# A change to a kernel

A Trainium2 kernel in Tile. Each change is traced through the code before it is run; then its result is given, and at the end why.

## The inputs

From the reference program:

~~~python
D_MODEL = 1024
BATCH = 1
SEQ = 512
DEPTH = 1
GRID_W = 64
CTX_LEN = 256
HEAD_DIM = 128
N_Q_HEADS = 4
N_KV_HEADS = 2
Q_PER_KV = N_Q_HEADS // N_KV_HEADS
ATTN_WIDTH = N_Q_HEADS * HEAD_DIM
KV_WIDTH = N_KV_HEADS * HEAD_DIM
AXIS_DIM = HEAD_DIM // 2
ROPE_THETA = 10000.0
Q_BLOCK = 128
CONV_WIDTH = D_MODEL - ATTN_WIDTH
CONV_K = 3
MIX_WIDTH = ATTN_WIDTH + CONV_WIDTH
Q_END = ATTN_WIDTH
K_END = Q_END + KV_WIDTH
KV_END = K_END + KV_WIDTH
CB_END = KV_END + CONV_WIDTH
CC_END = CB_END + CONV_WIDTH
IN_COLS = CC_END + CONV_WIDTH
N_EXPERTS = 32
TOP_K = 4
D_FF = D_MODEL
SWIGLU_LIMIT = 7.0
SWIGLU_ALPHA = 1.702
MOE_BLOCK = 128
N_MOD = 6
NORM_EPS = 1e-6
kernel_name = "hybrid_conv_gqa_moe_prefix_dit_block"
_first_inputs = setup_inputs
_narrow_inputs = setup_inputs
~~~

The reference program's inputs, by name, type and shape:

~~~text
x: float32 [1, 512, 1024]
c: float32 [1, 1024]
ctx: float32 [1, 256, 1024]
c_ctx: float32 [1024]
w_ada: float32 [1, 1024, 6144]
b_ada: float32 [1, 6144]
g_norm1: float32 [1, 1024]
g_norm2: float32 [1, 1024]
w_in: float32 [1, 1024, 2560]
g_q: float32 [1, 128]
g_k: float32 [1, 128]
w_conv: float32 [1, 3, 512]
w_out: float32 [1, 1024, 1024]
w_router: float32 [1, 1024, 32]
b_router: float32 [1, 32]
w_gate_up: float32 [1, 32, 1024, 2048]
b_gate_up: float32 [1, 32, 2048]
w_down: float32 [1, 32, 1024, 1024]
b_down: float32 [1, 32, 1024]
g_final: float32 [1024]
~~~

## The kernel

This version passes the check below. Parts that the changes do not touch are left out, as marked.

~~~python
from contextlib import ExitStack
import numpy as np
import concourse.bass as bass
import concourse.tile as tile
from concourse import mybir
from concourse._compat import with_exitstack
import concourse._compat as _compat
def _warn_once_fixed(msg, *args, **kwargs):
    kwargs.pop("level", None)
_compat.warn_once_per_call_stack = _warn_once_fixed
_compat.log.warn_once_per_call_stack = _warn_once_fixed
try:
    bass.log.warn_once_per_call_stack = _warn_once_fixed
except Exception:
    pass
F32 = mybir.dt.float32
F32R = mybir.dt.float32r
BF16 = mybir.dt.bfloat16
I32 = mybir.dt.int32
U32 = mybir.dt.uint32
AF = mybir.ActivationFunctionType
OP = mybir.AluOpType
AX = mybir.AxisListType
PSUM = bass.MemoryType.PSUM
DRAM = bass.MemoryType.DRAM
ENG = mybir.EngineType
P = 128
D = 1024
KC = D // P
SEQ = 512
NT = SEQ // P
CTX = 256
NC_T = CTX // P
HD = 128
NQ = 4
NKV = 2
NK = (SEQ + CTX) // P
E = 32
TOPK = 4
NOV = 16
LIN = 8.0
EPS = 1e-6
LIMIT = 7.0
ALPHA = 1.702
SCALE = HD ** -0.5
RING = 3
RING2 = 4
RING3 = 1
ROWS_AT = 13
ON_POOL = (6, 8, 10, 12)
BIAS_AT = (26, 37, 41)
HL = 6
PLAN = ("a0 a1 ctx a2 a3 a4 a5 a6 a7 kv0 xa kv1 xb small q0 r0 r1 q1 r2 r3 cc0 cc1 r4 r5 cx0 r6 r7 r8 cx1 r9 r10 r11 cb0 "
        "r12 r13 r14 cb1 r15 w01 w00 w11 w10")
SPREAD = {9: 3, 10: 5}
SPREAD_END = {6: 0, 7: 1, 8: 2, 9: 4, 10: 6, 11: 7}
SAFE = "the value is built on chip from counts and stays in the range"
def raw_ap(t, offset, dims):
    return bass.AP(tensor=t.tensor, offset=t.offset + offset, ap=dims)
@with_exitstack
def dit_block(ctx, tc, x, c, cx, c_ctx, w_ada, b_ada, g_norm1, g_norm2, w_in, g_q, g_k, w_conv, w_out,
# ... lines 62 to 64 left out
    V, S, G, T, DQ = nc.vector, nc.scalar, nc.gpsimd, nc.tensor, nc.sync
    cst = ctx.enter_context(tc.tile_pool(name="cst", bufs=1))
    ringp = ctx.enter_context(tc.tile_pool(name="ring", bufs=RING))
    hlp = ctx.enter_context(tc.tile_pool(name="hl", bufs=HL))
    xp = ctx.enter_context(tc.tile_pool(name="xp", bufs=1))
    psA = ctx.enter_context(tc.tile_pool(name="psA", bufs=1, space=PSUM))
    psT = ctx.enter_context(tc.tile_pool(name="psT", bufs=1, space=PSUM))
    dram = ctx.enter_context(tc.tile_pool(name="dram", bufs=1, space=DRAM))
    ctx.enter_context(tc.manual_schedule())
    def pair(tag):
        return psA.tile([P, 2, 512], F32, name=tag)
    def bank(tag=None):
        state["bank"] += 1
        return psT.tile([P, 512], F32, name=tag or "TV"[state["bank"] % 2])
    def flat(ap):
        return ap.rearrange("p a b -> p (a b)")
    plan, chunks = [], {}
    state = {"next": 0, "ring": [ringp] * RING, "slot": 0, "bank": 0, "summed": False, "late": 0}
    def add(key, ap, shape):
        plan.append((key, ap, shape))
    def fetch():
        i = state["next"]
        if i >= len(plan):
            return
        key, ap, shape = plan[i]
        if key[0] == "sum" and not state["summed"]:
            state["late"] += 1
            return
        state["next"] += 1
        if callable(ap):
            ap()
            fetch()
            return
        pool = state["ring"][state["slot"] % len(state["ring"])]
        state["slot"] += 1
        t = pool.tile([P, 2048], F32, name="raw")
        if key[0] == "sum":
            ap = ACC[ap * P:(ap + 1) * P, :]
        if key[0] == "rows":
            ap = H2[ap * 2 * P:(ap + 1) * 2 * P, :].rearrange("(t p) d -> p t d", p=P)
        DQ.dma_start(t[:, 0:shape[0]] if len(shape) == 1 else t.rearrange("p (a b) -> p a b", a=shape[0]), ap)
        chunks[key] = t
    def split(key, into=None, eng=V):
        t = chunks.pop(key)
        res = []
        for h in range(2):
            src = t[:, h * 1024:(h + 1) * 1024]
            if into is None:
                hi = hlp.tile([P, 1024], F32R, name="hi")
                lo = hlp.tile([P, 1024], F32R, name="lo")
            else:
                hi, lo = into[:, 2 * h, :], into[:, 2 * h + 1, :]
            S.activation(hi, src, AF.Copy)
            eng.tensor_sub(lo, src, hi)
            res.append((hi, lo))
        fetch()
        return res
    def mm3(o, lh, ll, rh, rl, start, stop):
        T.matmul(o, lh, rh, start=start, stop=False)
        T.matmul(o, lh, rl, start=False, stop=False)
        T.matmul(o, ll, rh, start=False, stop=stop)
    ident = cst.tile([P, P], F32)
    iota = cst.tile([P, P], F32)
    rank = cst.tile([P, NT, E], F32)
    tokp1 = cst.tile([P, NT], F32)
    p513 = cst.tile([P, 1], F32)
    ones_bf = cst.tile([P, P], BF16)
    ones_f = cst.tile([P, P], F32)
    spread = cst.tile([E, 2 * E + 2], F32)
    Ej = cst.tile([P, NT * TOPK, E], F32)
    rk = cst.tile([P, NT * TOPK], F32)
    gates = cst.tile([P, NT * TOPK], F32)
    Mk = cst.tile([P, NT, E], BF16)
    mcol = cst.tile([P, 16], F32)
    front, early = ExitStack(), ExitStack()
    ep = early.enter_context(tc.tile_pool(name="ep", bufs=1, side="right"))
    fp = front.enter_context(tc.tile_pool(name="fp", bufs=1))
    t4 = front.enter_context(tc.tile_pool(name="t4", bufs=3))
    crows = fp.tile([16, P], F32, name="crows", tag="oh")
    DQ.dma_start(crows[0:8, :], c.rearrange("b (k n) -> (b k) n", n=P))
    S.dma_start(crows[8:16, :], c_ctx.rearrange("(k n) -> k n", n=P))
    rows = fp.tile([64, P], F32, name="rows")
    S.dma_start(rows[0:8, :], g_norm1.rearrange("b (k n) -> (b k) n", n=P))
    S.dma_start(rows[8:24, :], raw_ap(b_ada, 0, [[P, 16], [1, P]]))
    S.dma_start(rows[24:36, :], raw_ap(w_conv, 0, [[P, 12], [1, P]]))
    S.dma_start(rows[36:44, :], g_norm2.rearrange("b (k n) -> (b k) n", n=P))
    ada_w, inp, F2 = 6 * D, w_in.shape[2], 2 * D
    xs = {}
    rg = ep.tile([P, 768], F32, name="rg")
    rope_t = rg[:, 0:512].rearrange("p (t c a f) -> p t c a f", t=NT, c=2, a=2)
    gqk = rg[:, 512:768].rearrange("p (a d) -> p a d", a=2)
    wr = fp.tile([P, KC, E], F32)
    br = fp.tile([P, E], F32)
    def load_ctx():
        t = fp.tile([P, NC_T, D], F32, name="ctx_t", tag="s8a")
        xs["ctx"] = t
        for i in range(NC_T):
            DQ.dma_start(t[:, i, :], cx[0, i * P:(i + 1) * P, :])
    def load_x(i0):
        if i0 == 0:
            xs["x"] = fp.tile([P, NT, D], F32, name="x_t", tag="s16x")
        for i in range(i0, i0 + 2):
            DQ.dma_start(xs["x"][:, i, :], x[0, i * P:(i + 1) * P, :])
    def load_small():
        DQ.dma_start(rg[:, 0:512], rope.rearrange("p t c a f -> p (t c a f)"))
        DQ.dma_start(gqk[:, 0, :], raw_ap(g_q, 0, [[0, P], [1, P]]))
        DQ.dma_start(gqk[:, 1, :], raw_ap(g_k, 0, [[0, P], [1, P]]))
        DQ.dma_start(wr, raw_ap(w_router, 0, [[E, P], [P * E, KC], [1, E]]))
        DQ.dma_start(br, raw_ap(b_router, 0, [[0, P], [1, E]]))
    def add_in(name, col, h):
        add((name, h), raw_ap(w_in, h * 4 * P * inp + col, [[inp, P], [P * inp, 4], [1, 512]]), [4, 512])
    def add_rest(*ids):
        for i in ids:
            hf, k = divmod(i, KC)
            add(("rest", i), raw_ap(w_ada, k * P * ada_w + 2048 + hf * 2048, [[ada_w, P], [1, 2048]]), [2048])
    def add_wo(n, h):
        add(("wo", n, h), raw_ap(w_out, h * 4 * P * D + n * 512, [[D, P], [P * D, 4], [1, 512]]), [4, 512])
    cols_of = {"kv": 512, "q": 0, "cc": 1536, "cx": 2048, "cb": 1024}
    for item in PLAN.split():
        if item in ("ctx", "xa", "xb", "small"):
            add(item, {"ctx": load_ctx, "xa": lambda: load_x(0), "xb": lambda: load_x(2), "small": load_small}[item],
                None)
        elif item[0] == "a":
            k = int(item[1:])
            add(("ada", k), raw_ap(w_ada, k * P * ada_w, [[ada_w, P], [1, 2048]]), [2048])
        elif item[0] == "r":
            add_rest(int(item[1:]))
        elif item[0] == "w":
            add_wo(int(item[1]), int(item[2]))
        else:
            add_in(item[:-1], cols_of[item[:-1]], int(item[-1]))
    def add_rows(e, s):
        i = e * 12 + s - ROWS_AT
        if i in (0, 1):
            add(("rows", i), i, [2, D])
    for e in range(E):
        for h in range(2):
            for j in range(4):
                add(("gu", e, h, j),
                    raw_ap(w_gate_up, e * D * F2 + (j // 2) * 4 * P * F2 + (j % 2) * D + h * 512,
                           [[F2, P], [P * F2, 4], [1, 512]]), [4, 512])
                add_rows(e, 4 * h + j)
        for j in range(4):
            add(("dn", e, j), raw_ap(w_down, e * D * D + j * 2 * P * D, [[D, P], [P * D, 2], [1, D]]), [2, D])
            add_rows(e, 8 + j)
    add("gain", raw_ap(g_final, 0, [[0, P], [1, D]]), [D])
    for t in range(NT):
        add(("sum", t), t, [D])
    for _ in range(RING):
        fetch()
    warm = fp.tile([P, 1], F32)
    V.memset(warm, 0.0)
    S.activation(warm, warm, AF.Sigmoid)
    jp = t4.tile([P, P], I32, name="jp", tag="t4")
    G.iota(jp, pattern=[[1, P]], base=0, channel_multiplier=-1)
    V.tensor_scalar(ident, jp, 0.0, None, op0=OP.is_equal)
    tp = bank()
    T.transpose(tp[:, 0:16], crows, ident[0:16, 0:16])
    upper = fp.tile([P, P], BF16)
    V.tensor_scalar(upper, jp, 0.0, None, op0=OP.is_gt)
    V.memset(spread, 1.0)
    V.tensor_scalar(spread[:, 0:E], jp[0:E, 0:E], 0.0, None, op0=OP.is_gt)
    V.tensor_scalar(spread[:, E:2 * E], jp[0:E, 0:E], 0.0, None, op0=OP.is_equal)
    G.iota(iota, pattern=[[1, P]], base=0, channel_multiplier=0, allow_small_or_imprecise_dtypes=True)
    G.iota(tokp1, pattern=[[P, NT]], base=1, channel_multiplier=1, allow_small_or_imprecise_dtypes=True)
    G.iota(p513, pattern=[[0, 1]], base=SEQ + 1, channel_multiplier=1, allow_small_or_imprecise_dtypes=True)
    G.memset(ones_bf, 1.0)
    G.memset(ones_f, 1.0)
    def rnorm(name, ssq, n, width):
        hx = fp.tile([P, n], F32, name=name + "_h")
        y = fp.tile([P, n], F32, name=name + "_r")
        t = fp.tile([P, n], F32, name=name + "_t")
        newton(y, hx, t, ssq, n, width)
        return y
    def newton(*args):
        for _ in newton_steps(*args):
            pass
    def newton_steps(y, hx, t, ssq, n, width):
        V.tensor_scalar(hx, ssq, -0.5 / width, -0.5 * EPS, op0=OP.mult, op1=OP.add)
        yield
        V.tensor_scalar(t.bitcast(I32), hx.bitcast(I32), 1, None, op0=OP.logical_shift_right)
        yield
        V.tensor_scalar(y.bitcast(I32), t.bitcast(I32), -1.0, float(0x5F3759DF + 0x3FC00000), op0=OP.mult, op1=OP.add)
        yield
        for _ in range(3):
            if n == 1:
                V.scalar_tensor_tensor(t, y, hx, y, op0=OP.mult, op1=OP.mult)
            else:
                V.tensor_mul(t, y, y)
                yield
                V.tensor_mul(t, t, hx)
            yield
            V.scalar_tensor_tensor(y, t, 1.5, y, op0=OP.add, op1=OP.mult)
            yield
    ccol = fp.tile([P, 16], F32)
    V.tensor_copy(ccol, tp[:, 0:16])
    sg = fp.tile([P, 16], F32)
    S.activation(sg, ccol, AF.Sigmoid)
    sl = fp.tile([P, 2, KC], F32)
    V.tensor_mul(flat(sl), ccol, sg)
    c4 = fp.tile([P, KC, 4], F32R, name="c4", tag="e0")
    c4f = fp.tile([P, KC, 4], F32, name="c4f", tag="e1")
    slp = sl.rearrange("p a k -> p k a")
    V.tensor_copy(c4[:, :, 0:2], slp)
    V.tensor_sub(c4[:, :, 2:4], slp, c4[:, :, 0:2])
    G.memset(c4f, 0.0)
    G.tensor_copy(c4f[:, :, 0:2], slp)
    ssq = {"c": fp.tile([P, NC_T], F32, name="ssq_c"), "x": fp.tile([P, NT], F32, name="ssq_x")}
    def square(key, src, i):
        j = t4.tile([P, D], F32, name="t4")
        S.activation(j, src[:, i, :], AF.Square, accum_out=ssq[key][:, i:i + 1])
    ad = [pair("S"), pair("J")]
    for k in range(KC):
        raw = chunks.pop(("ada", k))
        def whole(h):
            for n in range(2):
                T.matmul(ad[h][0:4, n, :], c4f[:, k, :], raw[:, h * 1024 + n * 512:h * 1024 + n * 512 + 512],
                         start=k == 0, stop=k == KC - 1)
        if k == 3:
            whole(0)
        else:
            hi = hlp.tile([P, 1024], F32R, name="hi")
            lo = hlp.tile([P, 1024], F32R, name="lo")
            S.activation(hi, raw[:, 0:1024], AF.Copy)
            V.tensor_sub(lo, raw[:, 0:1024], hi)
        whole(1)
        if k != 3:
            for w, last in ((hi, False), (lo, True)):
                for n in range(2):
                    T.matmul(ad[0][0:4, n, :], c4[:, k, :], w[:, n * 512:(n + 1) * 512],
                             start=(k == 0 and not last), stop=(k == KC - 1 and last))
        fetch()
        if k == 3:
# ... lines 298 to 304 left out
            cols = fp.tile([P, 44], F32)
            V.tensor_copy(cols, tp[:, 0:44])
    ctxt = xs["ctx"]
    mod4 = ep.tile([4, 2 * D], F32, name="mod4", tag="s8d")
# ... lines 309 to 314 left out
    m4 = fp.tile([P, 16, 4], F32)
    V.tensor_copy(flat(m4), tp[:, 0:64])
    mod = fp.tile([P, 2, 16], F32)
# ... lines 318 to 321 left out
    hT = [(fp, ep)[i].tile([P, KC, SEQ], F32R, name=f"hT{i}", tag=f"s16h{i}") for i in range(2)]
    hcT = [ep.tile([P, KC, CTX], F32R, name=f"hcT{i}", tag=("s8b", "s8d")[i]) for i in range(2)]
    vrow = ep.tile([P, NK, 256], F32, name="vrow")
    def turn(src, n, cond, dst, k0):
        w = n * P
        per = 512 // w
        p_ = bank()
        h32 = t4.tile([P, 512], F32, name="t4")
# ... lines 330 to 340 left out
    def proj_rows(tag, hs, toks, w, between=None):
        a = pair(tag)
        for k in range(KC):
            hi, lo = w[k // 2]
            sl_ = slice((k % 2) * 512, (k % 2) * 512 + 512)
            for n, t in enumerate(toks):
                ts_ = slice(t * P, (t + 1) * P)
                mm3(a[:, n, :], hs[0][:, k, ts_], hs[1][:, k, ts_], hi[:, sl_], lo[:, sl_], k == 0, k == KC - 1)
            if between:
                between(k)
        return a
    tabs = {}
    def make_tabs(g):
        t_ = fp.tile([P, 2, NT, P], F32, name="tabs", tag=f"mix{1 - g}")
        for cs in range(2):
            for t in range(NT):
                G.tensor_tensor(t_[:, cs, t, :].rearrange("p (h d f) -> p h d f", h=2, d=2),
                                gqk[:, g, :].rearrange("p (h d f) -> p h d f", h=2, d=2),
                                rope_t[:, t, cs, :, None, :].to_broadcast([P, 2, 2, 32]), op=OP.mult)
        tabs[g] = t_
    ssk = fp.tile([P, NK * NKV], F32)
    ssqh = fp.tile([P, NT * NQ], F32)
    def head_ss(dst, a, lo_, nh):
        sq = t4.tile([P, 2, nh, HD], F32, name="t4")
        S.activation(sq.rearrange("p a h d -> p a (h d)"), a[:, :, lo_:lo_ + nh * HD], AF.Square)
        V.tensor_reduce(dst, sq.rearrange("p a h d -> p (a h) d"), axis=AX.X, op=OP.add)
    def rope_pair(dst, a, lo_, nh, g, t0):
        src = a[:, :, lo_:lo_ + nh * HD]
        ca = t4.tile([P, 2, nh * HD], F32, name="t4")
        sb = t4.tile([P, 2, nh * HD], F32, name="t4")
        for dst_, cs in ((ca, 0), (sb, 1)):
            V.tensor_tensor(dst_.rearrange("p a (h d) -> p a h d", h=nh), src.rearrange("p a (h d) -> p a h d", h=nh),
                            tabs[g][:, cs, t0:t0 + 2, None, :].to_broadcast([P, 2, nh, HD]), op=OP.mult)
        cv = ca.rearrange("p a (h d f) -> p (a h) d f", d=2, f=32)
        sv = sb.rearrange("p a (h d f) -> p (a h) d f", d=2, f=32)
        dv = dst.rearrange("p a (h d f) -> p (a h) d f", d=2, f=32)
        V.tensor_sub(dv[:, :, 0, :], cv[:, :, 0, :], sv[:, :, 1, :])
        V.tensor_add(dv[:, :, 1, :], cv[:, :, 1, :], sv[:, :, 0, :])
    def kv_out(a, t0):
        kd = krow[:, t0:t0 + 2, :]
        if t0 < NT:
            rope_pair(kd, a, 0, NKV, 1, t0)
        else:
            V.tensor_tensor(kd.rearrange("p a (h d) -> p a h d", h=NKV),
                            a[:, :, 0:256].rearrange("p a (h d) -> p a h d", h=NKV),
                            gqk[:, 1, None, None, :].to_broadcast([P, 2, NKV, HD]), op=OP.mult)
        S.activation(vrow[:, t0:t0 + 2, :], a[:, :, 256:512], AF.Copy)
        head_ss(ssk[:, t0 * NKV:(t0 + 2) * NKV], a, 0, NKV)
    def k_norm():
        r = rnorm("rk", ssk, NK * NKV, HD)
        k3 = krow.rearrange("p a (h d) -> p (a h) d", h=NKV)
        V.tensor_tensor(k3, k3, r[:, :, None].to_broadcast([P, NK * NKV, HD]), op=OP.mult)
    def q_out(a, t0):
        rope_pair(qrow[:, t0:t0 + 2, :], a, 0, NQ, 0, t0)
        head_ss(ssqh[:, t0 * NQ:(t0 + 2) * NQ], a, 0, NQ)
    def rest(*ids):
        for i in ids:
            hf, k = divmod(i, KC)
            t = chunks.pop(("rest", i))
            v = acc[:, hf * 2048:(hf + 1) * 2048]
            if i < 8:
                V.scalar_tensor_tensor(v, t, sl[:, 0, k:k + 1], v, op0=OP.mult, op1=OP.add)
            else:
                S.activation(t, t, AF.Copy, scale=sl[:, 0, k:k + 1])
                G.tensor_add(v, v, t)
            fetch()
# ... lines 407 to 421 left out
    AHEAD = 2
    def turn_ahead(k):
        if 0 <= k < KC:
            turn(xt, NT, 0, hT, k)
# ... lines 426 to 428 left out
    krow = ep.tile([P, NK, 256], F32, name="krow", tag="s8b")
    kv_out(a, NT)
    a = a2
    acc = fp.tile([P, 4 * D], F32, name="acc", tag="s16x")
    G.memset(acc, 0.0)
    DQ.dma_start(acc[0:1, :], raw_ap(b_ada, 2 * D, [[4 * D, 1], [1, 4 * D]]))
    make_tabs(0)
    rest(0, 1)
# ... lines 437 to 440 left out
    qrow = fp.tile([P, NT, 512], F32, name="qrow", tag="s8a")
# ... lines 442 to 449 left out
    qk = ep.tile([P, NQ * SEQ + NKV * NK * P], F32, name="qk")
    qT = qk[:, 0:4 * SEQ].rearrange("p (h t) -> p h t", h=NQ)
    kT = qk[:, 4 * SEQ:4 * SEQ + 2 * NK * P].rearrange("p (h t) -> p h t", h=NKV)
    ccf = ep.tile([P, 4, SEQ], F32, name="ccf", tag="s8d")
    ccs, cvl, yx = None, None, None
    def turn_k(t0):
        p_ = bank()
        for h in range(NKV):
            for i in range(2):
                T.transpose(p_[:, (2 * h + i) * P:(2 * h + i + 1) * P], krow[:, t0 + i, h * HD:(h + 1) * HD], ident)
        S.activation(kT[:, :, t0 * P:(t0 + 2) * P], p_.rearrange("p (h t) -> p h t", h=NKV), AF.Copy)
    def turn_q(t):
        p_ = bank()
        for h in range(NQ):
            T.transpose(p_[:, h * P:(h + 1) * P], qrow[:, t, h * HD:(h + 1) * HD], ident)
        S.activation(qT[:, :, t * P:(t + 1) * P], p_.rearrange("p (h t) -> p h t", h=NQ), AF.Copy)
    jobs = {}
    def conv_job(w, m):
        if m % 2 == 0:
            jobs["J"] = pair("J")
        o = jobs["J"][:, m % 2, :]
        for k in range(KC):
            hi, lo = w[k // 2]
            sl_ = slice((k % 2) * 512 + m * P, (k % 2) * 512 + (m + 1) * P)
            mm3(o, hi[:, sl_], lo[:, sl_], hT[0][:, k, :], hT[1][:, k, :], k == 0, k == KC - 1)
        return o
    def conv(m):
        u, y = ccf[:, m, :], yx[:, m // 2, m % 2 * 512:m % 2 * 512 + 512]
        cw = [cols[:, 24 + 4 * j + m:25 + 4 * j + m] for j in range(3)]
        S.activation(y, u, AF.Copy, scale=cw[1])
        V.scalar_tensor_tensor(y[:, 1:], u[:, :SEQ - 1], cw[0], y[:, 1:], op0=OP.mult, op1=OP.add)
        V.scalar_tensor_tensor(y[:, :SEQ - 1], u[:, 1:], cw[2], y[:, :SEQ - 1], op0=OP.mult, op1=OP.add)
    def gated(o, m):
        y = yx[:, m // 2, m % 2 * 512:m % 2 * 512 + 512]
        V.tensor_mul(y, o, y)
        S.activation(ccs[:, m, :], y, AF.Copy)
        V.tensor_sub(cvl[:, m, :], y, ccs[:, m, :])
    units = [(h, t) for t in range(NT) for h in range(NQ)]
    prob, stat, PT, mix, pv = {}, {}, {}, {}, {}
    def scores(u):
        h, t = units[u]
        av = flat(pair("S"))
        T.matmul(av[:, 0:512], qT[:, h, t * P:(t + 1) * P], kT[:, h // 2, 0:512], start=True, stop=True)
        T.matmul(av[:, 512:768], qT[:, h, t * P:(t + 1) * P], kT[:, h // 2, 512:768], start=True, stop=True)
        st = t4.tile([P, 4], F32, name="st", tag="st")
        V.tensor_reduce(st[:, 0:1], av[:, 0:768], axis=AX.X, op=OP.max)
        i = t * NQ + h
        V.tensor_scalar(st[:, 2:3], st[:, 0:1], rq[:, i:i + 1], -1.0, op0=OP.mult, op1=OP.mult)
        pr = ep.tile([P, 768], F32, name="pr", tag="rg")
        S.activation(pr, av[:, 0:768], AF.Exp, bias=st[:, 2:3], scale=rq[:, i:i + 1], accum_out=st[:, 3:4])
        prob[u], stat[u] = pr, st
    def norm_p(u):
        st, pr = stat.pop(u), prob[u]
        V.reciprocal(st[:, 3:4], st[:, 3:4])
        S.activation(pr, pr, AF.Copy, scale=st[:, 3:4])
    def turn_p(u):
        pr = prob.pop(u)
        p_ = flat(pair("R"))
        for i in range(NK):
            T.transpose(p_[:, i * P:(i + 1) * P], pr[:, i * P:(i + 1) * P], ident)
        PT[u] = xp.tile([P, NK, P], F32, name="PT", tag=("xh", "xl")[u % 2])
        S.activation(flat(PT[u]), p_[:, 0:768], AF.Copy)
    def values(u):
        h, t = units[u]
        pt = PT.pop(u)
        if h == 0:
            pv[t] = bank("V")
        for i in range(NK):
            T.matmul(pv[t][:, h * P:(h + 1) * P], vrow[:, i, (h // 2) * HD:(h // 2 + 1) * HD], pt[:, i, :],
                     start=i == 0, stop=i == NK - 1)
        if h == NQ - 1:
            p_ = pv.pop(t)
            mix[t] = fp.tile([P, 2, NQ * P], F32R, name="mix", tag=f"mix{t % 2}")
            S.activation(mix[t][:, 0, :], p_, AF.Copy)
            V.tensor_sub(mix[t][:, 1, :], p_, mix[t][:, 0, :])
    def spread_rows(i):
        d = acc[:, i * 512:(i + 1) * 512]
        p_ = bank("T")
        T.matmul(p_, ones_f, d, start=True, stop=True)
        S.activation(d, p_, AF.Copy)
    gt1, sh2, sc2, gt2 = (acc[:, i * D:(i + 1) * D] for i in range(4))
    crow = fp.tile([P, E], F32, name="crow", tag="e1")
    ssw = fp.tile([P, E], F32, name="ssw", tag="e0")
    def router_consts(part):
        p_ = bank("T")
        if part:
            T.matmul(p_[:, 0:E], ones_f, ssw, start=True, stop=True)
            V.tensor_add(crow, p_[:, 0:E], br)
            return
        for i in range(16):
            T.matmul(p_[:, 32 * i:32 * i + 32], acc[:, D + i * P:D + (i + 1) * P], ones_f[:, 0:32], start=True, stop=True)
        V.tensor_copy(mcol, p_[:, 0:512:32])
        V.scalar_tensor_tensor(mcol[:, 8:16], mcol[:, 8:16], 1.0, cols[:, 36:44], op0=OP.add, op1=OP.mult)
        sw = t4.tile([P, KC, E], F32, name="t4")
        V.tensor_tensor(sw, wr, mcol[:, 0:8, None].to_broadcast([P, KC, E]), op=OP.mult)
        V.tensor_reduce(ssw, sw.rearrange("p k e -> p e k"), axis=AX.X, op=OP.add)
        V.tensor_tensor(wr, wr, mcol[:, 8:16, None].to_broadcast([P, KC, E]), op=OP.mult)
    def out_job(t, o, n, part):
        ts_ = slice(t * P, (t + 1) * P)
        for k in (range(4, 8), range(4))[part]:
            hi, lo = wo[n][k // 4][k // 2 % 2]
            sl_ = slice((k % 2) * 512, (k % 2) * 512 + 512)
            if k < NQ:
                lh, ll = mix[t][:, 0, k * P:(k + 1) * P], mix[t][:, 1, k * P:(k + 1) * P]
            else:
                lh, ll = ccs[:, k - NQ, ts_], cvl[:, k - NQ, ts_]
            mm3(o[:, n, :], lh, ll, hi[:, sl_], lo[:, sl_], k == 4, k == 3)
    ss2 = fp.tile([P, NT, 2], F32)
    def residual(n, t, o):
        xv = x1[:, t, n * 512:(n + 1) * 512]
        tm = t4.tile([P, 512], F32, name="t4")
        V.tensor_tensor(tm, o[:, n, :], gt1[:, n * 512:(n + 1) * 512], op=OP.mult)
        V.tensor_add(xv, xv, tm)
    def square2(n, t):
        j = t4.tile([P, 512], F32, name="t4")
        S.activation(j, x1[:, t, n * 512:(n + 1) * 512], AF.Square, accum_out=ss2[:, t, n:n + 1])
    H2 = dram.tile([SEQ + P, D], F32, name="H2")
    ACC = dram.tile([SEQ + P, D], F32, name="ACC")
    pbs, r2s = {}, {}
    m8 = fp.tile([P, NT, 8], F32)
    i8 = fp.tile([P, NT, 8], U32)
    ix = fp.tile([P, NT, TOPK], F32)
    gsum = fp.tile([P, NT], F32)
    ssum = fp.tile([P, NT], F32)
    pick = fp.tile([P, NT, 2], F32)
    onehot = fp.tile([P, NT, P], F32, name="onehot", tag="oh")
    tabA = fp.tile([64, P], F32, name="tabA", tag="rows")
    def turn_x1(t, n, pa=None):
        if pa is None:
            pa = bank("T")
        for k in range(4):
            T.transpose(pa[:, k * P:(k + 1) * P], x1[:, t, (4 * n + k) * P:(4 * n + k + 1) * P], ident)
        S.activation(x1T[:, n * 512:(n + 1) * 512], pa, AF.Copy)
    def logits_of(t, tag, eng=V):
        pb = pbs[t] = bank(tag)
        for k in range(KC):
            T.matmul(pb[0:E, 0:P], wr[:, k, :], x1T[:, k * P:(k + 1) * P], start=k == 0, stop=k == KC - 1)
        if eng is S:
            S.activation(scr[0:E, 0:P], pb[0:E, 0:P], AF.Copy)
        else:
            V.tensor_copy(scr[0:E, 0:P], pb[0:E, 0:P])
    def inv_rms(t):
        V.tensor_add(ssum[:, t:t + 1], ss2[:, t, 0:1], ss2[:, t, 1:2])
        r2s[t] = rnorm(f"n2{t}", ssum[:, t:t + 1], 1, D)
    def rank_a(t):
        pb = pbs[t]
        js = slice(t * TOPK, (t + 1) * TOPK)
        lg = t4.tile([P, E], F32, name="lg", tag="lg", bufs=1)
        T.transpose(pb[:, 128:128 + E], scr[0:E, 0:P], ident[0:E, 0:E])
        V.scalar_tensor_tensor(lg, pb[:, 128:128 + E], r2s[t], crow, op0=OP.mult, op1=OP.add)
        if "lg" in dbg:
            DQ.dma_start(dbg["lg"][t * P:(t + 1) * P, :], lg)
        V.max(m8[:, t, :], lg)
        V.max_index(i8[:, t, :], m8[:, t, :], lg)
        V.tensor_copy(ix[:, t, :], i8[:, t, 0:TOPK])
        V.tensor_tensor(Ej[:, js, :], iota[:, None, 0:E].to_broadcast([P, TOPK, E]),
                        ix[:, t, :, None].to_broadcast([P, TOPK, E]), op=OP.is_equal)
        with nc.allow_low_precision(reason="sums of one-hot rows are 0 or 1"):
            V.tensor_reduce(Mk[:, t, :], Ej[:, js, :].rearrange("p j e -> p e j"), axis=AX.X, op=OP.add)
    def rank_b(t):
        pb = pbs[t]
        js = slice(t * TOPK, (t + 1) * TOPK)
        pc = pb[:, 160:160 + E]
        T.matmul(pc, upper, Mk[:, t, :], start=True, stop=t == 0)
        for t2 in range(t):
            T.matmul(pc, ones_bf, Mk[:, t2, :], start=False, stop=t2 == t - 1)
# ... lines 616 to 621 left out
        S.activation(gates[:, js], gates[:, js], AF.Exp, accum_out=gsum[:, t:t + 1])
    def first_expert(t, gp, halves=(0, 1)):
        for k in range(4 * halves[0], 4 * halves[-1] + 4):
            T.matmul(gp[k // 4][:, (k % 4) * P:(k % 4 + 1) * P], x1[:, t, k * P:(k + 1) * P], onehot[:, t, :],
                     start=t == 0 and k % 4 == 0, stop=t == NT - 1 and k % 4 == 3, skip_group_check=True)
    def slots(t):
        pb = pbs[t]
        js = slice(t * TOPK, (t + 1) * TOPK)
        V.reciprocal(gsum[:, t:t + 1], gsum[:, t:t + 1])
        V.tensor_scalar(gates[:, js], gates[:, js], gsum[:, t:t + 1], None, op0=OP.mult)
        jk = scr[:, P:2 * P].rearrange("p (j e) -> p j e", j=TOPK)
        V.tensor_tensor(jk, Ej[:, js, :], pb[:, None, 160:160 + E].to_broadcast([P, TOPK, E]), op=OP.mult)
        V.tensor_reduce(rk[:, js], jk, axis=AX.X, op=OP.add)
        vt = scr[:, 2 * P:4 * P].rearrange("p (j a e) -> p j a e", j=TOPK, a=2)
        V.tensor_scalar(vt[:, :, 0, :], Ej[:, js, :], tokp1[:, t:t + 1], None, op0=OP.mult)
        V.tensor_tensor(vt[:, :, 1, :], Ej[:, js, :], gates[:, js, None].to_broadcast([P, TOPK, E]), op=OP.mult)
        for j in range(TOPK):
            V.tensor_scalar(scr[:, (4 + j) * P:(5 + j) * P], iota, rk[:, t * TOPK + j:t * TOPK + j + 1], None,
                            op0=OP.is_equal)
    def slots_sum(t):
        pb = pbs[t]
        vt = scr[:, 2 * P:4 * P].rearrange("p (j a e) -> p j a e", j=TOPK, a=2)
        for j in range(TOPK):
            T.matmul(pb[0:2 * E, 256:384], vt[:, j].rearrange("p a e -> p (a e)"), scr[:, (4 + j) * P:(5 + j) * P],
                     start=j == 0, stop=j == TOPK - 1)
        if t == 0:
            V.tensor_copy(tabA, pb[0:2 * E, 256:384])
        else:
            V.tensor_add(tabA, tabA, pb[0:2 * E, 256:384])
    def second_norm(t):
        h2 = t4.tile([P, D], F32, name="t4")
        S.activation(h2, x1[:, t, :], AF.Copy, scale=r2s[t])
        G.tensor_mul(h2, h2, sc2)
        G.tensor_add(h2, h2, sh2)
        G.dma_start(H2[t * P:(t + 1) * P, :], h2)
    steps = [("gu", e, h, j) if h < 2 else ("dn", e, j) for e in range(E) for h in range(3) for j in range(4)]
    parts = {}
    def ahead(i, eng=V):
        if i < len(steps):
            parts[i] = split(steps[i], eng=eng)
    S.activation(warm, warm, AF.Exp)
    o = conv_job(w, 0)
    S.activation(ccf[:, 0, :], o, AF.Copy)
    turn_k(4)
    turn_k(0)
    q_out(a2, 2)
    rq = rnorm("rq", ssqh, NT * NQ, HD)
    V.tensor_scalar(rq, rq, SCALE, None, op0=OP.mult)
    o = conv_job(w, 1)
    S.activation(ccf[:, 1, :], o, AF.Copy)
    turn_k(2)
    for t in range(NT):
        turn_q(t)
    rest(5)
    w2 = split(("cx", 0))
    wo = {0: [None, None], 1: [None, None]}
    zero = t4.tile([P, D], F32, name="t4")
    G.memset(zero, 0.0)
    G.dma_start(H2[SEQ:SEQ + P, :], zero)
    G.dma_start(ACC[SEQ:SEQ + P, :], zero)
    for s in range(16):
        scores(s)
        if s >= 13 and s % 2 == 1:
            rank_a((s - 13) // 2)
        if s >= 12 and s % 2 == 0:
            turn_x1((s - 12) // 2, 0)
        norm_p(s)
        if s == 0:
            rest(6)
        if s == 1:
            w2 += split(("cx", 1))
        if s == 3:
            w = split(("cb", 0))
        if s == 5:
            w += split(("cb", 1))
        if s == 7:
            wo[0][1] = split(("wo", 0, 1))
        if s == 9:
            wo[0][0] = split(("wo", 0, 0))
        if s == 10:
            hx = ep.tile([P, 4, 1024], F32R, name="hx", tag="s16h1")
            wo[1][1] = split(("wo", 1, 1), hx)
            wo[1][0] = split(("wo", 1, 0))
        if s < 2:
            o = conv_job(w, 2 + s)
            S.activation(ccf[:, 2 + s, :], o, AF.Copy)
            rest(*((7, 8), (9,))[s])
        elif s < 6:
            o = conv_job(w2, s - 2)
            V.tensor_mul(ccf[:, s - 2, :], o, ccf[:, s - 2, :])
            rest(*((10, 11), (12,), (13,), (14,))[s - 2])
            if s == 2:
                yx = fp.tile([P, 2, D], F32, name="yx", tag="s8a")
            conv(s - 2)
        elif s < 10:
            m = s - 6
            if m == 0:
                ccs = ep.tile([P, 4, SEQ], F32R, name="ccs", tag="s8d")
                cvl = ep.tile([P, 4, SEQ], F32R, name="cvl", tag="s8b")
            o = conv_job(w, m)
            gated(o, m)
            if s == 6:
                rest(15)
            if s == 8:
                router_consts(0)
            if s == 9:
                x1 = fp.tile([P, NT, D], F32, name="x1", tag="s16h0")
                for t in range(NT):
                    G.dma_start(x1[:, t, :], x[0, t * P:(t + 1) * P, :])
                G.dma_start(yx[:, 1, :], raw_ap(g_norm2, 0, [[0, P], [1, D]]))
        else:
            t, n = divmod(s - 10, 2)
            if n == 0:
                jobs["J"] = pair("J")
            o = jobs["J"]
            out_job(t, o, n, 0)
            if n == 0 and t > 0:
                turn_x1(t - 1, 1)
                inv_rms(t - 1)
            if n == 1 and t > 0:
                rank_b(t - 1)
                slots(t - 1)
            out_job(t, o, n, 1)
            residual(n, t, o)
            if n == 0 and t > 0:
                logits_of(t - 1, "T")
                second_norm(t - 1)
            if n == 1 and t > 0:
                slots_sum(t - 1)
            if n == 1:
                x1T, scr = yx[:, 1, :], yx[:, 0, :]
                DQ.dma_start(ACC[t * P:(t + 1) * P, :], x1[:, t, :])
        if s in SPREAD:
            spread_rows(SPREAD[s])
        if s > 0:
            values(s - 1)
        if s == 8:
            router_consts(1)
        turn_p(s)
        if s in SPREAD_END:
            spread_rows(SPREAD_END[s])
        if s >= 10:
            square2(n, t)
        if s == 11:
            V.scalar_tensor_tensor(sc2, sc2, 1.0, yx[:, 1, :], op0=OP.add, op1=OP.mult)
    t = NT - 1
    o, o2 = pair("S"), pair("R")
    out_job(t, o, 0, 0)
    turn_x1(t - 1, 0)
    values(15)
    out_job(t, o2, 1, 0)
    ahead(0)
    early.close()
    right = ExitStack()
    rp2 = right.enter_context(tc.tile_pool(name="rp2", bufs=RING2, reuse_waits="tile", side="right"))
    m1 = right.enter_context(tc.tile_pool(name="m1", bufs=1, reuse_waits="tile", side="right"))
    state["ring"] = [ringp] + [rp2] * RING2 + [ringp] * (RING - 1)
    state["slot"] = 1
    bias = m1.tile([P, D], F32R, name="bias")
    braw = m1.tile([P, D], F32, name="y", bufs=2)
    gt2r = m1.tile([P, D], F32, name="gt2r")
    fetch()
    for q in range(4):
        DQ.dma_start(braw[q * E:(q + 1) * E, :], b_gate_up[0, :, (q // 2) * D:(q // 2 + 1) * D])
    for _ in range(RING2 - 1):
        fetch()
    turn_x1(t - 1, 1)
    inv_rms(t - 1)
    out_job(t, o, 0, 1)
    logits_of(t - 1, "T")
    residual(0, t, o)
    square2(0, t)
    ahead(1, G)
    out_job(t, o2, 1, 1)
    turn_x1(t, 0, pair("S")[:, 0, :])
    residual(1, t, o2)
    gp = [pair("J")[:, 0, :], pair("R")[:, 0, :]]
    first_expert(0, gp, (0,))
    turn_x1(t, 1, bank("V"))
    square2(1, t)
    DQ.dma_start(ACC[t * P:(t + 1) * P, :], x1[:, t, :])
    rank_a(t - 1)
    first_expert(0, gp, (1,))
    S.activation(gt2r, gt2, AF.Copy)
    inv_rms(t)
    logits_of(t, "V", S)
    ahead(2, G)
    rank_b(t - 1)
    first_expert(1, gp, (0,))
    rank_a(t)
    first_expert(1, gp, (1,))
    first_expert(2, gp)
    rank_b(t)
    slots(t - 1)
    first_expert(t, gp)
    xh0 = xp.tile([P, KC, P], F32R, name="xh")
    xl0 = xp.tile([P, KC, P], F32R, name="xl")
    xf = [t4.tile([P, 4, P], F32, name="t4") for _ in range(2)]
    for k in range(4):
        S.activation(xf[0][:, k, :], gp[0][:, k * P:(k + 1) * P], AF.Identity, scale=mcol[:, 8 + k:9 + k],
                     bias=mcol[:, k:k + 1])
    for k in range(4):
# ... lines 824 to 834 left out
    def products(i, between=None):
        e, s = divmod(i, 12)
        prt = parts.pop(i)
        if s < 8:
            h, j = divmod(s, 4)
# ... lines 840 to 850 left out
            if j == 3:
                T.matmul(a[:, 0, :], selr[:, 0, e:e + 1].to_broadcast([P, P]),
                         bias[:, h * 512:(h + 1) * 512], start=False, stop=True)
            if j >= 3:
                T.matmul(a[:, n, :], selr[:, n, e:e + 1].to_broadcast([P, P]),
                         bias[:, h * 512:(h + 1) * 512], start=False, stop=True)
        else:
            j = s - 8
# ... lines 859 to 882 left out
    def slot_table(pool, name, src, n):
        p_ = bank()
        T.transpose(p_[:, 0:2 * n], src, ident[0:2 * n, 0:2 * n])
        tb = cst.tile([P, 2 * n], F32, name=name + "_t")
        V.tensor_copy(tb, p_[:, 0:2 * n])
        ad_ = pool.tile([P, n], F32, name=name + "_a")
        V.tensor_scalar(ad_, tb[:, 0:n], 0.0, p513, op0=OP.is_equal, op1=OP.mult)
        idx = cst.tile([P, n], I32, name=name + "_i")
        V.scalar_tensor_tensor(idx, tb[:, 0:n], -1.0, ad_, op0=OP.add, op1=OP.add)
        return idx, tb[:, n:2 * n], tb[:, 0:n]
    selr = m1.tile([P, 2, E], F32R, name="selr")
    sgn = m1.tile([P, 1], F32, name="sgn")
    col = m1.tile([P, 2], F32, name="col")
    def biases():
        bhi = m1.tile([P, D], F32R, name="y", bufs=2)
        sel = t4.tile([P, 2, E], F32, name="t4")
# ... lines 899 to 907 left out
        V.scalar_tensor_tensor(bias, bhi, sgn, braw, op0=OP.mult, op1=OP.add)
    def biases_down(part):
        if part == 0:
            state["bd"] = m1.tile([P, D], F32, name="y", bufs=2)
            for q in range(4):
                G.dma_start(state["bd"][q * E:(q + 1) * E, :], b_down[0])
            ge = m2.tile([P, NT * TOPK, E], F32, name="ge", tag="back")
# ... lines 915 to 921 left out
            state["ge"] = ge
        elif part == 1:
            p_ = bank()
            for t in range(NT):
# ... lines 926 to 929 left out
        else:
            bhi = m1.tile([P, D], F32R, name="y", bufs=2)
            S.activation(bhi, state["bd"], AF.Copy)
            V.scalar_tensor_tensor(biasd, bhi, sgn, state["bd"], op0=OP.mult, op1=OP.add)
    def count_blocks(part):
        if part == 0:
# ... lines 936 to 938 left out
            nb = state["nb"] = m1.tile([E, 4], F32, name="nb")
# ... lines 940 to 944 left out
        p_ = bank()
        T.matmul(p_[:, 0:2 * E + 2], state["nb"][:, 0:1].to_broadcast([E, P]), spread, start=True, stop=True)
        V.tensor_copy(pblk, p_[:, 0:2 * E + 2])
        V.tensor_copy(nov, pblk[0:1, 2 * E:2 * E + 2])
    nov = cst.tile([1, 2], I32)
    pblk = cst.tile([P, 2 * E + 2], F32)
# ... lines 951 to 970 left out
    m2 = left.enter_context(tc.tile_pool(name="m2", bufs=1, reuse_waits="tile"))
    biasd = m2.tile([P, D], F32R, name="biasd")
    gall = m2.tile([P, SEQ], F32R, name="gall")
    def gather(e):
        t = m1.tile([P, D], F32, name="xg")
        G.indirect_dma_start(out=t, out_offset=None, in_=H2[:, :],
                             in_offset=bass.IndirectOffsetOnAxis(ap=idx[:, e:e + 1], axis=0))
        xg[e] = t
    def turn_x(e):
        xh = xp.tile([P, KC, P], F32R, name="xh")
        xl = xp.tile([P, KC, P], F32R, name="xl")
        t = xg.pop(e)
        for hf in range(2):
            p_ = bank()
# ... lines 985 to 991 left out
    def spots(e):
        oh = m1.tile([P, NT, 2, P], F32R, name="oh", tag="xg")
        for i in range(2):
            for t in range(NT):
                G.tensor_scalar(oh[:, t, i, :], iota, rank[:, t, e + i:e + i + 1], None, op0=OP.is_equal)
        state["oh"] = oh
        for i, pool in enumerate((xp, m3)):
            xT[e + i] = (pool.tile([P, KC, P], F32R, name="xh"), pool.tile([P, KC, P], F32R, name="xl"))
    def collect(e, k0):
        p_ = bank().rearrange("p (k i n) -> p k i n", k=2, i=2)
        for k in range(2):
            c_ = slice((k0 + k) * P, (k0 + k + 1) * P)
            for t in range(NT):
                for part in range(2):
                    T.matmul(p_[:, k].rearrange("p i n -> p (i n)"), rows2[:, t, part, c_],
                             state["oh"][:, t].rearrange("p i n -> p (i n)"),
                             start=t == 0 and part == 0, stop=t == NT - 1 and part == 1)
        for i in range(2):
            xh, xl = xT[e + i]
            S.activation(xh[:, k0:k0 + 2, :], p_[:, :, i, :], AF.Copy)
            V.tensor_sub(xl[:, k0:k0 + 2, :], p_[:, :, i, :], xh[:, k0:k0 + 2, :])
    KSILU = float(LIMIT * ALPHA / (1.0 + np.exp(-LIMIT * ALPHA)))
    def swiglu(pool, src):
        sg_ = pool.tile([P, 512], F32, name="sg")
        S.activation(sg_, src[:, 0, :], AF.Silu, scale=ALPHA)
        lm = pool.tile([P, 512], F32, name="lm")
        V.tensor_scalar(lm, src[:, 1, :], LIMIT + 1.0, 1.0 - LIMIT, op0=OP.min, op1=OP.max)
        V.scalar_tensor_tensor(sg_, sg_, KSILU, lm, op0=OP.min, op1=OP.mult)
        return sg_
    def turn_a(e, h):
        t = act.pop((e, h))
        p_ = pair("J")[:, 0, :] if e == E - 1 else bank()
        for k in range(4):
            T.transpose(p_[:, k * P:(k + 1) * P], t[:, k * P:(k + 1) * P], ident)
        ah = m2.tile([P, 4, P], F32R, name="ah", bufs=2)
        al = m2.tile([P, 4, P], F32R, name="al", bufs=2)
        S.activation(flat(ah), p_, AF.Copy)
        V.tensor_sub(flat(al), p_, flat(ah))
        aT[e, h] = (ah, al)
    def scatter(y, ix_):
        G.indirect_dma_start(out=ACC[:, :], out_offset=bass.IndirectOffsetOnAxis(ap=ix_, axis=0),
                             in_=y, in_offset=None, compute_op=OP.add)
    G.tensor_scalar(gsl, gsl, 1.0 / ALPHA, None, op0=OP.mult)
    def weigh(y, a, g):
        for n in range(2):
            S.activation(y[:, n * 512:(n + 1) * 512], a[n], AF.Copy, scale=g)
        G.tensor_mul(y, y, gt2r)
    def overflow():
        ov = ExitStack()
        op_ = ov.enter_context(tc.tile_pool(name="op", bufs=1, reuse_waits="tile"))
        nv = nc.values_load(nov[0:1, 0:1], min_val=0, max_val=NOV, skip_runtime_bounds_check_because=SAFE)
        eti = op_.tile([1, NOV], I32, name="eti")
        with tc.If(nv > 0):
            n = NT * TOPK
            blk = op_.tile([P, 4, n], F32, name="blk")
# ... lines 1047 to 1050 left out
            rin = op_.tile([P, n], F32, name="rin")
            V.scalar_tensor_tensor(rin, blk[:, 0, :], -float(P), rk, op0=OP.mult, op1=OP.add)
            pe = op_.tile([P, n, E], F32, name="pe")
# ... lines 1054 to 1059 left out
            for i in range(n):
                vt = op_.tile([P, 2, NOV], F32, name="vt", bufs=2)
# ... lines 1062 to 1065 left out
                R = op_.tile([P, P], F32, name="R", bufs=2)
                V.tensor_scalar(R, iota, rin[:, i:i + 1], None, op0=OP.is_equal)
                T.matmul(p_[0:2 * NOV, 0:P], flat(vt), R, start=i == 0, stop=i == n - 1)
            tbo = op_.tile([2 * NOV, P], F32, name="tbo")
# ... lines 1070 to 1077 left out
            w1 = op_.tile([1, NOV, E], F32, name="w1")
            w2 = op_.tile([1, NOV, E], F32, name="w2")
# ... lines 1080 to 1083 left out
            et = op_.tile([1, NOV], F32, name="et")
            V.tensor_reduce(et, w1, axis=AX.X, op=OP.add)
            V.tensor_copy(eti, et)
            with tc.For_i(0, nv, 1):
                ev = nc.values_load(eti[0:1, 0:1], engines=[ENG.Pool], min_val=0, max_val=E - 1,
                                    skip_runtime_bounds_check_because=SAFE)
                t = op_.tile([P, D], F32, name="xo")
                G.indirect_dma_start(out=t, out_offset=None, in_=H2[:, :],
                                     in_offset=bass.IndirectOffsetOnAxis(ap=ixo[:, 0:1], axis=0))
                xf = op_.tile([P, KC, P], F32, name="xf")
# ... lines 1094 to 1099 left out
                bt = op_.tile([1, 2 * D], F32, name="bt")
                G.dma_start(bt, b_gate_up[0, bass.ds(ev, 1), :])
                V.tensor_scalar(bt[:, D:2 * D], bt[:, D:2 * D], 1.0, None, op0=OP.add)
                af = op_.tile([P, KC, P], F32, name="af")
                for h in range(2):
                    a = pair("J")
                    for j in range(4):
                        m, k0 = j % 2, j // 2 * 4
                        wt = op_.tile([P, 4, 512], F32, name="wt")
# ... lines 1109 to 1113 left out
                    for m in range(2):
                        T.matmul(a[:, m, :], ones_f[0:1, :], bt[:, m * D + h * 512:m * D + h * 512 + 512],
                                 start=False, stop=True)
                    sw = swiglu(op_, a)
                    p_ = bank()
# ... lines 1119 to 1122 left out
                for j in range(4):
                    wt = op_.tile([P, 2, D], F32, name="wt")
# ... lines 1125 to 1130 left out
                y = op_.tile([P, D], F32, name="xo")
                weigh(y, (a[:, 0, :], a[:, 1, :]), gto[:, 0:1])
                scatter(y, ixo[:, 0:1])
                for tab, dt in ((ixo, I32), (gto, F32), (eti, I32)):
                    tm = op_.tile([tab.shape[0], NOV - 1], dt, name="shift", bufs=2)
# ... lines 1136 to 1138 left out
    fin = m2.tile([P, 16], F32, name="fin")
    outs, yy = [], []
    halves = [slice(n * 512, (n + 1) * 512) for n in range(2)]
    def last_rows(n, c_):
        y = m1.tile([P, 512], F32, name="y", bufs=2)
        yh = m2.tile([P, 512], F32R, name="ah", bufs=2)
        yl = m2.tile([P, 512], F32R, name="al", bufs=2)
        V.scalar_tensor_tensor(y, dn[E - 1][n], gsl[:, E - 1:E], gt2r[:, c_], op0=OP.mult, op1=OP.mult)
        S.activation(yh, y, AF.Copy)
        yy.append((y, yh, yl))
    def bias_out(t):
        for n in range(2):
            T.matmul(outs[t][n], gall[:, t * P:(t + 1) * P], biasd[:, n * 512:(n + 1) * 512], start=True, stop=False)
    for i in range(3, len(steps)):
        e, s = divmod(i, 12)
        def prepare():
            if s == 9:
                turn_a(e, 1)
            ahead(i + 2, G if i + 2 in ON_POOL else V)
            if i + 2 - ROWS_AT in (0, 1):
                q = i + 2 - ROWS_AT
                src = chunks.pop(("rows", q))
                for t in range(2):
                    v = src[:, t * D:(t + 1) * D]
                    S.activation(rows2[:, 2 * q + t, 0, :], v, AF.Copy)
                    V.tensor_sub(rows2[:, 2 * q + t, 1, :], v, rows2[:, 2 * q + t, 0, :])
                fetch()
# ... lines 1166 to 1169 left out
        if s == 3 or s == 7:
            act[e, s // 4] = swiglu(m2, gu.pop((e, s // 4)))
        if s == 5:
            turn_a(e, 0)
# ... lines 1174 to 1180 left out
        if s == 4 and e == E - 1:
            back = m2.tile([P, NT, P], F32R, name="back")
# ... lines 1183 to 1189 left out
        if s == 11 and e < E - 1:
            y = m1.tile([P, D], F32, name="y", bufs=2)
            weigh(y, dn.pop(e), gsl[:, e:e + 1])
            scatter(y, idx[:, e:e + 1])
            if e == E - 2:
                state["summed"] = True
                for _ in range(state["late"]):
                    fetch()
# ... lines 1198 to 1202 left out
        if i == 6:
            overflow()
            m3 = left.enter_context(tc.tile_pool(name="m3", bufs=1, reuse_waits="tile"))
            rows2 = m3.tile([P, NT, 2, D], F32R, name="rows2")
            rp3 = left.enter_context(tc.tile_pool(name="rp3", bufs=RING3, reuse_waits="tile"))
# ... lines 1208 to 1212 left out
    junk = m1.tile([P, D], F32, name="junk", tag="xg")
    gain = chunks.pop("gain")[:, 0:D]
    for y, yh, yl in yy:
        V.tensor_sub(yl, y, yh)
    for t in range(NT):
# ... lines 1218 to 1220 left out
        for n, (y, yh, yl) in enumerate(yy):
            if t == 0:
                T.matmul(outs[t][n], back[:, t, :].bitcast(F32), y, start=False, stop=True)
            else:
                T.matmul(outs[t][n], back[:, t, :], yh, start=False, stop=False)
                T.matmul(outs[t][n], back[:, t, :], yl, start=False, stop=True)
    zs = [chunks.pop(("sum", t)) for t in range(NT)]
    def plus(t):
        for n, c_ in enumerate(halves):
            V.tensor_add(zs[t][:, c_], zs[t][:, c_], outs[t][n])
            S.activation(junk[:, c_], zs[t][:, c_], AF.Square, accum_out=fsq[:, n, t:t + 1])
            yield
    fsq = m2.tile([P, 2, NT], F32, name="fsq")
    def scaled(t0, n):
        V.tensor_add(fin[:, t0:t0 + n], fsq[:, 0, t0:t0 + n], fsq[:, 1, t0:t0 + n])
        yield
        yield from newton_steps(fin[:, 4 + t0:4 + t0 + n], fin[:, 8 + t0:8 + t0 + n], fin[:, 12 + t0:12 + t0 + n],
                                fin[:, t0:t0 + n], n, D)
    def finish(t):
        z, r = zs[t], fin[:, 4 + t:5 + t]
        ways = [slice(D, 2 * D)] if t else [slice(D, D + 512), slice(D + 512, 2 * D)]
        for w in ways:
            if t < 3:
                S.activation(z[:, w], z[:, w], AF.Copy, scale=r)
            else:
                V.scalar_tensor_tensor(z[:, w], z[:, 0:D], r, gain, op0=OP.mult, op1=OP.mult)
            DQ.dma_start(out[0, t * P:(t + 1) * P, w.start - D:w.stop - D], z[:, w])
    def in_turn(*gens):
        gens = list(gens)
        while gens:
            for g in list(gens):
                if next(g, gens) is gens:
                    gens.remove(g)
    def later(n, gen):
        for _ in range(n):
            yield
        yield from gen
# ... lines 1258 to 1265 left out
_INS = ["x", "c", "ctx", "c_ctx", "w_ada", "b_ada", "g_norm1", "g_norm2", "w_in", "g_q", "g_k", "w_conv", "w_out",
        "w_router", "b_router", "w_gate_up", "b_gate_up", "w_down", "b_down", "g_final"]
def rope_table():
    grid_w, axis_dim = 64, HD // 2
    t = np.arange(SEQ)
    inv = np.power(np.float32(10000.0), -np.arange(0, axis_dim, 2, dtype=np.float32) / np.float32(axis_dim))
    ang = np.stack([(t // grid_w).astype(np.float32)[:, None] * inv, (t % grid_w).astype(np.float32)[:, None] * inv], 1)
    tab = np.stack([np.cos(ang), np.sin(ang)], 1).astype(np.float32)
    return np.ascontiguousarray(tab.reshape(NT, P, 2, 2, axis_dim // 2).transpose(1, 0, 2, 3, 4))
def kernel(**inputs):
# ... lines 1276 to 1279 left out
    for name in _INS:
        a = np.ascontiguousarray(inputs[name])
        arrays[f"in_{name}_dram"] = a
        args.append(nc.dram_tensor(f"in_{name}_dram", a.shape, mybir.dt.from_np(a.dtype), kind="ExternalInput").ap())
    tab = rope_table()
    arrays["in_rope_dram"] = tab
    args.append(nc.dram_tensor("in_rope_dram", tab.shape, F32, kind="ExternalInput").ap())
    args.append(nc.dram_tensor("out_0_dram", (1, SEQ, D), F32, kind="ExternalOutput").ap())
# ... lines 1288 to 1292 left out
~~~

## The check

Each version is built for the chip and then run in the instruction-level simulator with its race detector on. The run must end, and the outputs must be finite and agree with the reference within bounds. A version can fail by a data race, a semaphore race, a deadlock, NaN or inf, wrong values, a read of memory that it has not written, or a refusal by the build. The simulator fills memory that was never written with NaN and refuses most reads of bytes that still belong to an earlier tile. Tile gives a tile its slot at its first write; tiles of one tag take their slots in the order in which the code first writes them, while other ready work may be reordered; a deadlock over slots is found when the kernel is built.

## Change 1, to the kernel above

~~~diff
--- before.py
+++ after.py
@@ -129,7 +129,8 @@
     tokp1 = cst.tile([P, NT], F32)
     p513 = cst.tile([P, 1], F32)
     ones_bf = cst.tile([P, P], BF16)
-    ones_f = cst.tile([P, P], F32)
+    ones_r = cst.tile([P, P], F32R)
+    ones_f = ones_r.bitcast(F32)
     spread = cst.tile([E, 2 * E + 2], F32)
     Ej = cst.tile([P, NT * TOPK, E], F32)
     rk = cst.tile([P, NT * TOPK], F32)
@@ -229,7 +230,7 @@
     G.iota(tokp1, pattern=[[P, NT]], base=1, channel_multiplier=1, allow_small_or_imprecise_dtypes=True)
     G.iota(p513, pattern=[[0, 1]], base=SEQ + 1, channel_multiplier=1, allow_small_or_imprecise_dtypes=True)
     G.memset(ones_bf, 1.0)
-    G.memset(ones_f, 1.0)
+    V.tensor_scalar(ones_r, jp, 0.0, 1.0, op0=OP.mult, op1=OP.add)
     def rnorm(name, ssq, n, width):
         hx = fp.tile([P, n], F32, name=name + "_h")
         y = fp.tile([P, n], F32, name=name + "_r")
@@ -522,11 +523,18 @@
             mix[t] = fp.tile([P, 2, NQ * P], F32R, name="mix", tag=f"mix{t % 2}")
             S.activation(mix[t][:, 0, :], p_, AF.Copy)
             V.tensor_sub(mix[t][:, 1, :], p_, mix[t][:, 0, :])
+    halved = {}
+    def halve(i):
+        d = acc[:, i * 512:(i + 1) * 512]
+        sp = halved[i] = t4.tile([P, 2, 512], F32R, name="t4")
+        S.activation(sp[:, 0, :], d, AF.Copy)
+        G.tensor_sub(sp[:, 1, :], d, sp[:, 0, :])
     def spread_rows(i):
-        d = acc[:, i * 512:(i + 1) * 512]
+        sp = halved.pop(i)
         p_ = bank("T")
-        T.matmul(p_, ones_f, d, start=True, stop=True)
-        S.activation(d, p_, AF.Copy)
+        for part in range(2):
+            T.matmul(p_, ones_r, sp[:, part, :], start=part == 0, stop=part == 1)
+        S.activation(acc[:, i * 512:(i + 1) * 512], p_, AF.Copy)
     gt1, sh2, sc2, gt2 = (acc[:, i * D:(i + 1) * D] for i in range(4))
     crow = fp.tile([P, E], F32, name="crow", tag="e1")
     ssw = fp.tile([P, E], F32, name="ssw", tag="e0")
@@ -680,6 +688,9 @@
     G.dma_start(H2[SEQ:SEQ + P, :], zero)
     G.dma_start(ACC[SEQ:SEQ + P, :], zero)
     for s in range(16):
+        for q in (SPREAD, SPREAD_END):
+            if s in q:
+                halve(q[s])
         scores(s)
         if s >= 13 and s % 2 == 1:
             rank_a((s - 13) // 2)
~~~

### Trace

1. The diff in order.
- `ones_f` becomes a bitcast view of a new tile `ones_r`: pool `cst`, [128,128] F32R, the same 512 bytes per partition.
- The fill moves from `G.memset(ones_f, 1.0)` to `V.tensor_scalar(ones_r, jp, 0.0, 1.0, mult, add)`.
- A new `halve(i)` takes a [128,2,512] F32R tile from `t4` (tag t4, 3 slots) and fills it from acc block i on S and G.
- `spread_rows` now pops that tile and runs two F32R matmuls into the T bank, then copies back over acc block i.
- The top of each unit iteration calls `halve` for the entries of `SPREAD` and `SPREAD_END`.

2. Who writes `ones_r` before it is read? `jp` comes from `G.iota` and holds n-p, from -127 to 127. The new line gives 0*jp+1, exactly 1.0 in each of 128x128 elements; a negative zero plus one is also one. The 32-bit integer input is converted to fp32 internally, exact below 2^24 as the Trainium skill's VectorE page says. `jp` occupies a t4 slot, and the read stands beside the `upper` and `spread` reads, before any later printed t4 tile. The printed readers of `ones_f` (`spread_rows`, `router_consts`, `overflow`) come much later. The view names the same tile, so the write and those reads meet on the same bytes.

3. Is the view legal where it is used? `router_consts` multiplies F32 `ssw` or `acc` by `ones_f`, now F32 through the bitcast, so both operands of each keep matching types. `ones_f[:, 0:32]` and `ones_f[0:1, :]` slice a view whose element size is unchanged, 4 bytes. The view is made before the first write, but a view carries no data; `gqk` is likewise formed before its DMA. Some users of `ones_f` may lie in partly left-out helpers; no shape or value has changed for them.

4. Operands of the new matmuls. Stationary `ones_r` is [128,128] F32R; moving `sp[:, part, :]` is [128,512] F32R; output is [128,512] F32, 2048 bytes, one bank. Both operands are written as F32R: `ones_r` by V, part 0 by `S.activation(..., AF.Copy)`, part 1 by `G.tensor_sub`. The G instruction has only SBUF operands: `d`, `sp[:,0,:]`, `sp[:,1,:]`. It therefore avoids the GpSimd exclusion from PSUM.

5. Accumulation flags. part 0 has start true, stop false; part 1 has start false, stop true. The Trainium skill's PSUM page says the first matmul clears the bits over the bank and the next adds where they are set. No other group is opened in this T tile between the two. The result is the column sum of hi plus that of lo, on all 128 rows. The copy out depends on both matmuls, and a following `bank("T")` tile cannot take the bank before that copy. The long-lived `pbs` T tiles first appear at s=12, after the last spread at s=11.

6. Does `halve` read finished acc data? `rest(i)` touches columns (i//8)*2048 onwards: ids 0-7 update blocks 0-3, ids 8-15 blocks 4-7. At s=0 `rest(7, 8)` ends the first half; at s=6 `rest(15)` ends the second.
- First trip, s=6: `halve(0)` precedes `rest(15)` in code. Is it too early? Block 0 was final at s=0, and `rest(15)` changes columns 2048-4095 only.
- s=7: block 1. s=8: block 2. s=9: blocks 3 and 4, the latter after s=6.
- s=10: blocks 5 and 6. Last, s=11: block 7.
Every source block is final, and the b_ada row was added before `rest(0, 1)`.

7. Does anything alter a block between its halving and spreading? At s=8, `router_consts(0)` reads columns D to 3D, blocks 2-5, still unspread. It only reads, and `halve(2)` has only read too; `spread_rows(2)` comes at the end of s=8, so those column sums remain valid. The in-place `sc2` update over blocks 4 and 5 is at the end of s=11, after spreads at s=9 and s=10. The overwrite by each final S copy follows the G and S reads of `d` through tracked dependencies: matmul part 1 needs the G result, and the copy needs the matmul.

8. Dictionary keys. `SPREAD` gives 3 and 5, `SPREAD_END` gives 0,1,2,4,6,7. Eight halves, eight pops, each in the same s as its halve. No pop can find a missing key. The new loop variable `q` is rebound by later printed loops before use.

9. Slots of tag t4, three of them, 4096 bytes each; [2,512] F32R is also 4096, so the tag does not grow. Could holding two halves starve a third user?
- s=8: h2, then `sw` in `router_consts(0)`: two live.
- s=9: h3 and h4 live; no printed t4 tile is requested before `spread_rows(3)`.
- s=10: h5, h6, then `tm` in `residual(0, 0, o)`: exactly three. h6 follows h3's slot and `tm` follows h4's, both released by s=9 matmuls. `spread_rows(5)` and `spread_rows(6)` precede `square2`, whose `j` finds h5's slot free.
- s=11: h7 takes h6's slot, released at the end of s=10; `tm` and then `j` reuse the s=10 `tm` and `j` slots after their last readers.
- s=12: nothing is halved; `tm`, `h2` and `j` remain as before.
No trip needs a fourth slot, and each needed release stands earlier in code.

10. Can the engine queues close a cycle? At s=9, G queues x1 loads into tag s16h0, which wait for hT[0]'s last matmul in `conv_job(w, 3)`. `halve(5)`'s subtraction lies behind those loads at s=10. The matmuls released first do not need h5: T reaches them before `spread_rows(5)`. `halve(4)`'s subtraction is ahead of the loads. At s=10 T waits for G only for work placed earlier. All waits point backwards in code order, and `manual_schedule` is entered for the whole kernel.

11. Values. hi is the F32R rounding of d, lo the remainder rounded again, and the ones are exact, so the residual error is that of a two-part split. `mm3` treats its data to the same width, additionally dropping the lo-lo term, which is absent here because ones have no low part. gt1 feeds x1 and hence routing, which makes it the most sensitive consumer, yet the residual stays at split level. `mcol` and `crow` come from the unspread acc in F32. An x1 shift at that level offers no visible route to a wrong expert choice beyond a near tie.

12. Weighing. No read before write, no slot shortage and no illegal operand was found. The riskiest new access is the pair of halves held across `tm` at s=10; it is closed by `spread_rows(4)` at the end of s=9, which frees the third slot. A lesser residue is how the builder takes the F32 view of an F32R tile; the types of each matmul pair agree. The forecast is that the version passes.

Verdict before the run: it passes the check (chance of passing: 88 in 100).

### Result

The version passed the check.

## Why change 1 passed

A near version deadlocked:

~~~text
DeadlockException: Deadlock detected!
Tile T_1921 (needed by I-1922, InstMatmult from kernel.py::536) is waiting for a slot of tag 'T' (without tag= or offset=, a tile's tag is its name) of pool 'psT' (bufs=1); all of that tag's slots are held by T_1888.
If the tiles on a line above must be live at the same time, raise bufs= for their tag or give some of them another tag.
  line 1302, in kernel: with tile.TileContext(nc) as tc:
~~~

From that version to this one:

~~~diff
--- before.py
+++ after.py
@@ -689,6 +689,7 @@
     G.dma_start(ACC[SEQ:SEQ + P, :], zero)
     for s in range(16):
-        if s in SPREAD:
-            halve(SPREAD[s])
+        for q in (SPREAD, SPREAD_END):
+            if s in q:
+                halve(q[s])
         scores(s)
         if s >= 13 and s % 2 == 1:
@@ -770,9 +771,5 @@
         turn_p(s)
         if s in SPREAD_END:
-            halve(SPREAD_END[s])
-            if s - 1 in SPREAD_END:
-                spread_rows(SPREAD_END[s - 1])
-        elif s - 1 in SPREAD_END:
-            spread_rows(SPREAD_END[s - 1])
+            spread_rows(SPREAD_END[s])
         if s >= 10:
             square2(n, t)
~~~

The easiest place to break is the single T bank, `bank("T")` with `psT` at bufs=1. The last spread, block 7, runs in trip s=11: `if s in SPREAD_END:` leads to `spread_rows(SPREAD_END[s])`, and its copy to `acc` ends that tile's use. Only at s=12 does `logits_of(t - 1, "T")` open `pbs[0]`, which s=13 still uses in `rank_a`, `rank_b`, `slots` and `slots_sum`. So the spread's tile and `pbs[0]` never have to be live together.

The near version called `spread_rows(SPREAD_END[s - 1])` one trip later. Block 7 then asked for T at the end of s=12, after `logits_of` had taken the bank. Its matmul needed a slot whose release stood behind the s=13 readers, later in the fixed order. The message says this: `T_1921`, needed by a matmul, waits for tag 'T', held by `T_1888`. It does not name the functions; likely they are the spread of block 7 and `pbs[0]`. The rule comes from the message: all of the tag's slots are held, and a tile that must be live beside the holder needs another slot.

The t4 halves also fit: at s=10 two halves and `tm` fill three slots, and `spread_rows(5)` and `spread_rows(6)` come before `square2` asks for another.

On a chip. No chip run of this version is shown, and a pass in the simulator leaves that open.

The trace in hindsight. The forecast was right. Step 5 decided it: "The long-lived `pbs` T tiles first appear at s=12, after the last spread at s=11." That is the ordering the near version broke. Step 12 ranked the t4 slots at s=10 as the riskiest access instead; the near run points to the T bank. The t4 count in step 9 recounts correctly.

Step 2 is false where it lists "readers of `ones_f` (`spread_rows`": after the change `spread_rows` multiplies by `ones_r`; the printed readers of `ones_f` are `router_consts` and `overflow`.

The result settles the doubt in step 12 about the F32 view of an F32R tile: the build took it, and the values stayed within bounds. Step 3 left helpers that are not printed open.

To carry over. When a use of a one-slot PSUM tag moves to a later trip, check whether a tile of that tag opened in between is still to be read after the moved use.
